# A change to a kernel

A Trainium2 kernel in raw Bass. Each change is traced through the code before it is run; then its result is given, and at the end why.

## The inputs

From the reference program:

~~~python
D_MODEL = 1024
BATCH = 1
SEQ = 1024
DEPTH = 2
DEC_BATCH = 8
DEC_SEQ = 4
PAST_LEN = 2048
PAGE_SIZE = 128
N_A_LAYERS = DEPTH // 2
N_B_LAYERS = DEPTH - N_A_LAYERS
SSM_GROUP = 16
SSM_GROUPS = D_MODEL // SSM_GROUP
SSM_STATE = 64
DT_MIN = 1e-3
DT_MAX = 1e-1
HEAD_DIM = 64
HEADS_PER_BRANCH = D_MODEL // HEAD_DIM
KV_HEADS_PER_BRANCH = 4
Q_PER_KV = HEADS_PER_BRANCH // KV_HEADS_PER_BRANCH
BRANCHES = ((128, 1), (512, 4), (2048, 16))
N_BRANCH = len(BRANCHES)
Q_WIDTH = N_BRANCH * HEADS_PER_BRANCH * HEAD_DIM
KV_WIDTH = N_BRANCH * 2 * KV_HEADS_PER_BRANCH * HEAD_DIM
ATTN_OUT = HEADS_PER_BRANCH * HEAD_DIM
D_FF = 4 * D_MODEL
ROPE_THETA = 10000.0
NORM_EPS = 1e-6
MAX_Q_BLOCK = 128
kernel_name = "yoco_s5_dilated_swa_decode_step"
~~~

The reference program's inputs, by name, type and shape:

~~~text
x_prompt: float32 [1, 1024, 1024]
x_sample: float32 [8, 4, 1024]
cache_kv_w128: float32 [8, 128, 2, 4, 64]
cache_kv_w512: float32 [8, 512, 2, 4, 64]
cache_kv_w2048: float32 [8, 2048, 2, 4, 64]
state_ssm_re: float32 [1, 8, 64, 64]
state_ssm_im: float32 [1, 8, 64, 64]
norm_mix: float32 [2, 1024]
norm_ffn: float32 [2, 1024]
ssm_a_re: float32 [1, 64, 64]
ssm_a_im: float32 [1, 64, 64]
ssm_log_dt: float32 [1, 64]
ssm_b_re: float32 [1, 64, 64, 16]
ssm_b_im: float32 [1, 64, 64, 16]
ssm_c_re: float32 [1, 64, 16, 64]
ssm_c_im: float32 [1, 64, 16, 64]
ssm_d: float32 [1, 1024]
w_glu: float32 [1, 1024, 2048]
kv_norm: float32 [1024]
w_kv: float32 [1024, 1536]
w_q: float32 [1, 1024, 3072]
w_o: float32 [1, 1024, 1024]
w_up: float32 [2, 1024, 4096]
w_down: float32 [2, 4096, 1024]
final_norm: float32 [1024]
~~~

## The kernel

This version passes the check below. Parts that the changes do not touch are left out, as marked.

~~~python
import concourse.bass as bass
from concourse import mybir
from contextlib import ExitStack
F32 = mybir.dt.float32
F32R = mybir.dt.float32r
ACT = mybir.ActivationFunctionType
ALU = mybir.AluOpType
AX = mybir.AxisListType
D = 1024
SEQ = 1024
NS, TS = 8, 4
NSMP = NS * TS
NT = SEQ + NSMP
KT = D // 128
TG, TW = 3, NT // 3
G, PST, GC = 64, 64, 16
NQ = G // 2
L = 8
NCH = SEQ // L
# ... lines 20 to 26 left out
H_AT = 0
RS_AT = H_AT + KT * NT * 4
TMP_AT = RS_AT + NT * 4
SMALL_AT = TMP_AT + 2 * NT * 4
XH_AT = SMALL_AT + 4096
XL_AT = XH_AT + KT * NT * 4
HIDH_AT = XL_AT + KT * NT * 4
HIDL_AT = HIDH_AT + 4 * NT * 4
RAW_AT = HIDL_AT + 4 * NT * 4
WH_AT = RAW_AT + 2 * 8192
# ... lines 37 to 57 left out
class Mem:
    def __init__(self, nc, ctx):
        self.nc, self.used, self.base = nc, [], (nc.sbuf_base + 31) // 32 * 32
        self.norm_signals, self.norms = None, 0
        self.ps = ctx.enter_context(nc.psum_tensor("PS", [128, 8, 512], F32))
        self.h = self.at("H", [128, KT, NT], F32, H_AT)
# ... lines 64 to 70 left out
        self.xl = self.at("XL", [128, KT, NT], F32R, XL_AT)
        self.hidh = self.at("HIDH", [128, 4, NT], F32R, HIDH_AT)
        self.hidl = self.at("HIDL", [128, 4, NT], F32R, HIDL_AT)
        self.raw = self.at("RAW", [128, 2, 2048], F32, RAW_AT)
# ... lines 75 to 80 left out
    def at(self, name, shape, dt, offset):
        return self.nc.alloc_sbuf_tensor_at(name, shape, dt, offset=self.base + offset)
    def dram(self, name, shape):
        return self.nc.dram_tensor(name, shape, F32).ap()
class Ahead:
# ... lines 86 to 89 left out
    def load(self, sp, slot=None):
        for at, dst, src in self.loads:
            if slot is None or at == slot:
                sp.dma_start(dst, src).then_inc(self.w_in[at], 16)
    def hi(self, act, slot=None):
        for s in range(2) if slot is None else (slot,):
            act.wait_ge(self.w_in[s], self.per_slot)
            self.nc.scalar.activation(self.m.wh[:, s, :], self.m.raw[:, s, :], ACT.Copy).then_inc(self.w_hi, 1)
# ... lines 98 to 105 left out
class Norm:
    def __init__(self, nc, m, gain, at, frees=0, sums=0):
        if m.norm_signals is None:
            sig = Signals(m, "nm")
            m.norm_signals = [sig(n) for n in ("x_free", "x_hi", "x_lo", "squared", "gathered", "parts", "summed", "mean", "final")]
        self.x_free, self.x_hi, self.x_lo, self.squared, self.gathered, self.parts, self.summed, self.mean, self.final = m.norm_signals
# ... lines 112 to 116 left out
    def hi(self, act, k):
        scale = 1.0 if self.gain is None else self.m.gain[:, self.gain, k:k + 1]
        self.nc.scalar.activation(self.m.xh[:, k, :], self.m.h[:, k, :], ACT.Copy, scale=scale).then_inc(self.x_hi, 1)
# ... lines 120 to 146 left out
    def sum_up(self, pe, outs):
# ... lines 148 to 152 left out
        mm.then_inc(self.summed, 1)
# ... lines 154 to 177 left out
def mlp_phase(nc, m, block, phase, ahead, norm, free, w_up, w_down, tail):
# ... lines 179 to 181 left out
    sig = Signals(m, phase)
# ... lines 183 to 209 left out
    def _(act):
        def split_hi(c, j):
            act.wait_ge(w_in[j % 2], 16 * (2 * c + j // 2) + 16)
            nc.scalar.activation(m.wh[:, j % 2, :], m.raw[:, j % 2, :], ACT.Copy).then_inc(w_hi, 1)
# ... lines 214 to 232 left out
    def _(dve):
# ... lines 234 to 237 left out
        def mean(part):
            dve.wait_ge(norm.summed, norm.sums + part + 1)
# ... lines 240 to 337 left out
    sig = Signals(m, phase)
# ... lines 339 to 341 left out
def mix_product_phase(nc, m, block, phase, w, gated, ahead, norm, w_next, before=None, ready=None):
    NB = KT if gated else KT // 2
    sig = Signals(m, phase)
# ... lines 345 to 373 left out
    def _(act):
        def split_hi(b2, s):
            act.wait_ge(w_in[s], per_load * b2 + per_load)
            nc.scalar.activation(m.wh[:, s, :], m.raw[:, s, :], ACT.Copy).then_inc(w_hi, 1)
# ... lines 378 to 484 left out
W_AT = XL_AT + 1024
# ... lines 486 to 490 left out
CRI_AT = PW_AT + 2 * 9 * NQ * 4
LAM_AT = CRI_AT + 2 * NQ * GC * 4
SX_AT = LAM_AT + 4 * NQ * 4
WT_AT = SX_AT + 2 * NS * NQ * 4
RSQ_AT = WT_AT + 4 * L * GC * 4
UC = NCH + 2 * NS
SEG = 8
NSEG = NCH // SEG
TWO_PI_INV = 0.15915494309189535
MAGIC = 12582912.0
PI_PARTS = (6.28125, 0.0019340515136718750, 1.2556659146e-06)
PI_MAX = 3.1415925
class S5Mem:
    def __init__(self, m):
        at = m.at
        self.xt = at("XT", [128, L, D], F32, U2_AT)
        self.e = at("E", [128, NQ, 2, 128], F32, EY_AT)
        self.t = at("T", [128, G, 128], F32, EY_AT)
        self.y1 = at("Y1", [128, KT, L, 128], F32, EY_AT)
        self.ur = at("UR", [128, G, L, GC], F32, W_AT)
        self.w = at("W", [128, NQ, 2, L, GC], F32, W_AT)
        self.dgm = [at("DGM0", [32, NQ // 2, GC], F32, XH_AT), at("DGM1", [32, NQ // 2, GC], F32, XL_AT)]
        self.urs = at("URS", [NS, (G + 2) * TS * GC], F32, XS_AT)
        self.xs = at("XS", [128, NCH + 1, 2, NQ], F32, XS_AT)
        self.bblk = at("BBLK", [128, NQ, 2, 32], F32, RAW_AT)
        self.ksb = at("KSB", [128, KT, 128], F32, RAW_AT + 8192)
        self.ysr = at("YSR", [128, KT, TS, 32], F32, XR_AT)
        self.stmp = at("STMP", [128, 2, NS, NQ], F32, WT_AT)
        self.u2 = at("U2", [128, G * UC + 24], F32, U2_AT)
        self.sxt = at("SXT", [NS, TS, D], F32, RAW_AT)
        self.cst = at("CST", [128, 2, 8, PST], F32, XS_AT + 16896)
        self.braw = at("BRAW", [128, 2, NQ, GC], F32, XS_AT + 20992)
        self.arow = at("AROW", [NQ, 3, 128], F32, XS_AT + 25088)
        self.dgr = at("DGR", [NQ, 2, 32], F32, XS_AT + 26624)
        self.ldt = at("LDT", [NQ, 2], F32, XS_AT + 26880)
        self.h0r = at("H0R", [128, 2, 2, 128], F32, XS_AT + 27136)
        self.grow = at("GROW", [1, 2, NQ * GC], F32, XS_AT + 29184)
        self.grows = at("GROWS", [48, 128], F32, XS_AT + 33280)
        self.xr = [at("XR", [128, 2, 512], F32, XR_AT), at("XR2", [128, 2, 512], F32, RAW_AT + 12288)]
        self.pt = at("PT", [128, 2, SEG, NQ], F32, XR_AT + 4096)
        self.strow = at("STROW", [128, 6, 128], F32, XR_AT)
        self.gs = at("GS", [128, KT, NSMP], F32, GS_AT)
        self.pw = at("PW", [128, 2, 9, NQ], F32, PW_AT)
        self.cri = at("CRI", [128, 2, NQ, GC], F32, CRI_AT)
        self.lam = at("LAM", [128, 2, 2, NQ], F32, LAM_AT)
# ... lines 536 to 542 stand in the diff
        self.scr = at("SCR", [128, 32, NQ], F32, H_AT)
        self.et = at("ET", [128, 2, 4, 2, L, GC], F32, H_AT + 4096)
        self.pa = at("PA", [128, 1024], F32, H_AT + 12288)
        self.pb = at("PB", [128, 1024], F32, H_AT + 16384)
        self.bb = at("BB", [128, 2, NQ, GC], F32, H_AT + 20480)
        self.junk = at("JUNK", [128, 2, D], F32, H_AT + 24576)
        self.one = at("ONE", [1, 64], F32, H_AT + 32768)
        self.dgmask = at("DGMASK", [32, GC], F32, H_AT + 33024)
    def xr_of(self, u):
        return self.xr[u % 4 // 2][:, u % 2]
    def states(self, lo):
        return self.xs[:, lo:lo + NCH].rearrange("p (s i) a q -> p s i a q", i=SEG)
    def u2v(self):
        return self.u2[:, 0:G * UC].rearrange("p (g j) -> p g j", j=UC)
    def u2_of(self, g, lo, n):
        return self.u2[:, UC * g + lo:UC * g + lo + n]
def bc(ap, axis, n):
    v = ap.unsqueeze(axis)
    shape = list(v.shape)
    shape[axis] = n
    return v.to_broadcast(shape)
class S5:
    def __init__(self, nc, m, s):
        sig = Signals(m, "s5")
        self.nc, self.m, self.s = nc, m, s
        self.x_in = [sig(f"x_in{i}") for i in range(4)]
        (self.ident_in, self.row_in, self.b_in, self.c_in, self.h_in, self.gain_in, self.g_in, self.smp_in, self.set0) = (
            sig(n) for n in ("ident_in", "row_in", "b_in", "c_in", "h_in", "gain_in", "g_in", "smp_in", "set0"))
        self.dt_row, self.row_t, self.h_t, self.c_t, self.gb_t, self.step_v, self.act_v, self.c_kept, self.params = (
            sig(n) for n in ("dt_row", "row_t", "h_t", "c_t", "gb_t", "step_v", "act_v", "c_kept", "params"))
        self.sq_smp, self.local, self.carried, self.k_out = (sig(n) for n in ("sq_smp", "local", "carried", "k_out"))
        self.squared, self.rs_step, self.root, self.u_rows, self.u_smp, self.u_zero, self.b_zero = (
            sig(n) for n in ("squared", "rs_step", "root", "u_rows", "u_smp", "u_zero", "b_zero"))
        self.u_turned, self.u_kept, self.s_turned, self.us_kept, self.et_ready, self.et_turned, self.e_kept = (
            sig(n) for n in ("u_turned", "u_kept", "s_turned", "us_kept", "et_ready", "et_turned", "e_kept"))
        self.inc_done, self.inc_kept, self.w_ready, self.t_zero = (sig(n) for n in ("inc_done", "inc_kept", "w_ready", "t_zero"))
        self.xr_in = [sig(f"xr_in{b}") for b in range(4)]
# ... lines 580 to 586 stand in the diff
        pe.wait_ge(self.gelu, 2 * k + 2)
        if k:
            pe.wait_ge(self.x_lo, k)
        else:
            pe.wait_ge(self.st_kept, 1)
        for t in range(L):
            mm = self.nc.tensor.transpose(self.m.ps[:, 6 + t // 4, 128 * (t % 4):128 * (t % 4) + 128], self.s.y1[:, k, t, :], self.m.ident[:])
        mm.then_inc(self.y_turned, 1)
def s5_phase(nc, m, block, s, f, a, outs, ahead):
    ps = m.ps
    S = lambda i: s.scr[:, i, :]
    xp = a["x_prompt"][0].rearrange("(p t) d -> p t d", p=128)
    xs_rows = a["x_sample"].rearrange("n t d -> (n t) d")
    UNITS = 2 * (L + 1)
    OWN_KEPT = range(3, KT - 1)
    def unit(u):
        return u % (L + 1), 1 - u // (L + 1)
    def h_rows(u):
        return 128 if unit(u)[0] < L else NSMP
    def set_of(x):
        return slice(TS, TS + L) if x else slice(0, TS)
    def bank4(lo, n):
        return ps[:, lo:lo + n, :].rearrange("p b n -> p (b n)")
    def y_view(k, r):
        return s.y1[:, k].rearrange("p t (x r c) -> p r x t c", r=2, c=GC)[:, r]
    @block.sync
    def _(sp):
        sp.dma_start(m.ident[:], a["c_ident"]).then_inc(f.ident_in, 16)
        for i, n in enumerate(("re", "im")):
            sp.dma_start(s.arow[:, i, :], a["ssm_a_" + n][0].rearrange("(q r) p -> q (r p)", r=2)).then_inc(f.row_in, 16)
        sp.dma_start(s.ldt[:], a["ssm_log_dt"][0].rearrange("(q r) -> q r", r=2)).then_inc(f.row_in, 16)
        for i, n in enumerate(("ssm_d", "norm_mix")):
            sp.dma_start(s.dgr[:, i, :], a[n][0].rearrange("(q x) -> q x", x=32)).then_inc(f.row_in, 16)
        sp.dma_start(s.sxt[:], a["x_sample"]).then_inc(f.smp_in, 16)
        for t in range(L):
            sp.dma_start(s.xt[:, t, :], xp[:, t, :]).then_inc(f.x_in[t // 2], 16)
        sp.wait_ge(f.t_zero, 1)
        sp.wait_ge(f.k_kept, 4)
        tv = s.t[:].rearrange("p (m x r) n -> p m x r n", x=4, r=2)
        for t in range(L):
# ... lines 627 to 632 stand in the diff
        sp.wait_ge(f.st_kept, 1)
        for i in range(2):
            sp.dma_start(outs[8 + i].rearrange("a b (q r) p -> (a b q) (r p)", r=2), s.strow[0:NQ, i, :]).then_inc(f.st_out, 16)
            ov = outs[10 + i].rearrange("a n (q r) p -> (a n q) (r p)", r=2)
            for j in range(2):
                sp.dma_start(ov[128 * j:128 * j + 128, :], s.strow[:, 2 + 2 * i + j, :]).then_inc(f.st_out, 16)
        sp.wait_ge(f.st_out, 96)
    @block.gpsimd
    def _(pool):
        pool.dma_start(s.grow[:], a["norm_mix"][0:1].rearrange("l (q r c) -> l r q c", r=2, c=GC)).then_inc(f.g_in, 16)
        for i, n in enumerate(("re", "im")):
            pool.dma_start(s.braw[:, i], a["ssm_b_" + n][0].rearrange("(q r) p c -> (r p) q c", r=2)).then_inc(f.b_in, 16)
        for i, n in enumerate(("re", "im")):
            pool.dma_start(s.cst[:, i], a["ssm_c_" + n][0].rearrange("(b g) c p -> (g c) b p", g=8)).then_inc(f.c_in, 16)
        for i, n in enumerate(("re", "im")):
            hv = a["state_ssm_" + n][0].rearrange("n (q r) p -> (n q) (r p)", r=2)
            pool.dma_start(s.h0r[:, i], hv.rearrange("(j x) y -> x j y", j=2)).then_inc(f.h_in, 16)
        for i, n in enumerate(("norm_mix", "norm_ffn")):
            pool.dma_start(s.grows[16 * i:16 * i + 16, :], a[n].rearrange("l (k p) -> (l k) p", p=128)).then_inc(f.gain_in, 16)
        pool.dma_start(s.grows[32:40, :], a["kv_norm"].rearrange("(k p) -> k p", p=128)).then_inc(f.gain_in, 16)
        pool.dma_start(s.grows[40:48, :], a["final_norm"].rearrange("(k p) -> k p", p=128)).then_inc(f.gain_in, 16)
        step = Chain(pool, f.rs_step)
        for x in range(2):
            rs = s.rsq[:, :, set_of(x)]
            if x == 0:
                pool.wait_ge(f.sq_smp, TS)
            else:
                pool.wait_ge(f.squared, L)
            step(nc.gpsimd.tensor_scalar(rs[:, 0], rs[:, 0], 1.0 / D, EPS, ALU.mult, ALU.add))
            pool.wait_ge(f.root, 2 * x + 2)
            step(nc.gpsimd.tensor_tensor(rs[:, 2], rs[:, 3], rs[:, 3], ALU.mult))
            step(nc.gpsimd.tensor_tensor(rs[:, 2], rs[:, 2], rs[:, 0], ALU.mult))
            step(nc.gpsimd.tensor_scalar(rs[:, 2], rs[:, 2], -0.5, 1.5, ALU.mult, ALU.add))
            step(nc.gpsimd.tensor_tensor(rs[:, 1], rs[:, 3], rs[:, 2], ALU.mult))
        pool.wait_ge(f.u_smp, TS)
        nc.gpsimd.memset(s.bblk[:], 0.0).then_inc(f.b_zero, 1)
        pool.wait_ge(f.b_zero, 1)
        pool.wait_ge(f.u_rows, L)
# ... lines 671 to 673 left out
        def load_x(u):
            t, half = unit(u)
            src = xp[:, t, :] if t < L else xs_rows
            pool.dma_start(s.xr_of(u)[0:h_rows(u), :], src[:, 512 * half:512 * half + 512]).then_inc(f.xr_in[u % 4], 16)
# ... lines 678 to 680 left out
        pool.wait_ge(f.inc_done, NQ)
        nc.gpsimd.memset(s.t[:], 0.0).then_inc(f.t_zero, 1)
        pool.wait_ge(f.t_zero, 1)
        pool.wait_ge(f.inc_kept, NQ // 2)
# ... lines 685 to 693 left out
        for u in range(4, UNITS):
            pool.wait_ge(f.h_turned, u - 3)
            load_x(u)
    @block.scalar
    def _(act):
# ... lines 699 to 711 left out
        def scale_samples():
            act.wait_ge(f.rs_step, 5)
            us = s.urs[:, TS * GC:TS * GC + G * TS * GC].rearrange("n (g t c) -> n g t c", t=TS, c=GC)
            for t in range(TS):
                nc.scalar.activation(us[:, :, t, :], s.sxt[:, t, :].rearrange("p (g c) -> p g c", c=GC), ACT.Copy,
                                     scale=s.rsq[0:NS, 1, t:t + 1]).then_inc(f.u_smp, 1)
        def scale_rows(lo, n):
            for t in range(lo, lo + n):
                nc.scalar.activation(s.ur[:, :, t, :], s.xt[:, t, :].rearrange("p (g c) -> p g c", c=GC), ACT.Copy,
                                     scale=s.rsq[:, 1, TS + t:TS + t + 1]).then_inc(f.u_rows, 1)
        def keep_e(ch):
            act.wait_ge(f.et_turned, ch + 1)
            nc.scalar.activation(s.e[:, 4 * ch:4 * ch + 4].rearrange("p q i s -> p (q i s)"), bank4(6, 2), ACT.Copy).then_inc(f.e_kept, 1)
        def keep_u(b):
            act.wait_ge(f.u_turned, b + 1)
            nc.scalar.activation(s.u2v()[:, 4 * b:4 * b + 4, 0:NCH], ps[:, b % 4, :].rearrange("p (g j) -> p g j", j=NCH),
                                 ACT.Copy).then_inc(f.u_kept, 1)
        def keep_sample():
# ... lines 730 to 732 left out
            nc.scalar.activation(s.u2v()[64:128, :, NCH:NCH + NS], v[64:128], ACT.Copy)
            nc.scalar.activation(s.u2v()[0:64, 0:G - 1, NCH + NS:UC], v[0:64, 1:G], ACT.Copy)
            nc.scalar.activation(s.u2v()[0:64, G - 1, NCH + NS:UC], ps[0:64, 5, 0:NS], ACT.Copy).then_inc(f.us_kept, 1)
        def keep_increments(p):
# ... lines 737 to 739 left out
            nc.scalar.activation(s.xs[:, 1:NCH + 1, :, 2 * p:2 * p + 2], v[:, 0:NCH], ACT.Copy)
            nc.scalar.activation(s.sx[:, :, :, 2 * p:2 * p + 2].rearrange("p i n q -> p n i q"), v[:, NCH:NCH + NS],
                                 ACT.Copy).then_inc(f.inc_kept, 1)
# ... lines 743 to 746 left out
        act.wait_ge(f.step_v, 9)
        nc.scalar.activation(S(8), S(7), ACT.Sin).then_inc(f.act_v, 1)
        nc.scalar.activation(S(9), S(7), ACT.Sin, scale=0.5).then_inc(f.act_v, 1)
        for t in range(4):
            square(t)
        root(0)
        for t in range(4, L):
            square(t)
        act.wait_ge(f.c_t, 1)
        for r, half in enumerate((slice(0, 64), slice(64, 128))):
            for i in range(2):
                src = ps[half, 2 + 2 * i:4 + 2 * i, :].rearrange("p b (q r c) -> p (b q) r c", r=2, c=GC)[:, :, r, :]
                nc.scalar.activation(s.cri[half, i], src, ACT.Copy, scale=-1.0 if i else 1.0).then_inc(f.c_kept, 1)
        act.wait_ge(f.h_t, 1)
        nc.scalar.activation(s.h0[:].rearrange("p i n q -> p (i n q)"), ps[:, 1, :], ACT.Copy)
        nc.scalar.activation(m.gain[:].rearrange("p a k -> p (a k)")[:, 0:48], ps[:, 7, 0:48], ACT.Copy).then_inc(f.c_kept, 1)
        root(1)
        scale_samples()
        keep_e(0)
        act.wait_ge(f.rs_step, 10)
        scale_rows(0, 3)
        keep_e(1)
        scale_rows(3, 3)
        keep_e(2)
        scale_rows(6, 2)
        keep_e(3)
        act.wait_ge(f.u_rows, L)
        for ch in range(4):
            for b in range(4 * ch, 4 * ch + 4):
                keep_u(b)
            keep_e(4 + ch)
            if ch == 0:
                keep_sample()
        for p in range(16):
            keep_increments(p)
        for b in range(4):
            act.wait_ge(f.k_done, b + 1)
            nc.scalar.activation(s.ksb[:, 2 * b:2 * b + 2].rearrange("p m n -> p (m n)"),
                                 ps[:, 4 + b % 2, 0:256], ACT.Copy).then_inc(f.k_kept, 1)
# ... lines 786 to 810 stand in the diff
                                 ps[:, 6 + r, :].rearrange("p (k t c) -> p k t c", k=KT, c=GC),
                                 ACT.Gelu_apprx_tanh).then_inc(f.ys_rows, 1)
        act.wait_ge(f.ys_turned, 1)
        nc.scalar.activation(s.gs[:].rearrange("p k (n t) -> p k t n", t=TS),
                             bank4(6, 2).rearrange("p (k t x) -> p k t x", k=KT, t=TS)[:, :, :, 0:NS], ACT.Copy).then_inc(f.ys_kept, 1)
        ahead.hi(act, 0)
        act.wait_ge(f.ys_kept, 1)
        for k in range(KT + 1):
            if k == 6:
                ahead.hi(act, 1)
            if k < KT:
                for r in range(2):
                    if k in OWN_KEPT:
                        act.wait_ge(f.summed, 2 * (k - OWN_KEPT[0]) + r + 1)
                        src = y_view(k, r)
                    else:
                        act.wait_ge(f.y_done, k + 1)
                        src = ps[:, 2 * (k % 3) + r, :].rearrange("p (x t c) -> p x t c", x=4, c=GC)
                    nc.scalar.activation(y_view(k, r), src, ACT.Gelu_apprx_tanh).then_inc(f.gelu, 1)
            if k:
                act.wait_ge(f.y_turned, k)
                nc.scalar.activation(m.xh[:, k - 1, SEQ:NT], s.gs[:, k - 1], ACT.Copy)
                nc.scalar.activation(m.xh[:, k - 1, 0:SEQ], bank4(6, 2), ACT.Copy).then_inc(f.x_hi, 1)
    @block.vector
    def _(dve):
        step = Chain(dve, f.step_v)
        nc.vector.memset(m.eps[:], EPS)
        nc.vector.memset(s.one[:], 1.0)
        nc.vector.memset(s.rsq[:, 0, 0:TS], 1.0).then_inc(f.set0, 1)
        nc.vector.memset(s.junk[:, 0, 0:128], 1.0).then_inc(f.set0, 1)
        dve.wait_ge(f.set0, 2)
        nc.vector.tensor_copy(m.ones[:], s.junk[:, 0, 0:128]).then_inc(f.set0, 1)
        nc.vector.memset(s.pw[:, 0, 0, :], 1.0)
        nc.vector.memset(s.pw[:, 1, 0, :], 0.0)
        nc.vector.memset(s.urs[:, 0:TS * GC], 0.0)
        nc.vector.memset(s.urs[:, (G + 1) * TS * GC:(G + 2) * TS * GC], 0.0)
        dve.wait_ge(f.row_in, 80)
        nc.vector.tensor_copy(s.arow[:, 2, :].rearrange("q (r p) -> q r p", r=2), bc(s.ldt[:], 2, PST))
        nc.vector.tensor_tensor(s.dgr[:, 0, :], s.dgr[:, 0, :], s.dgr[:, 1, :], ALU.mult).then_inc(f.dt_row, 1)
        dve.wait_ge(f.ident_in, 16)
        nc.vector.tensor_tensor(s.dgmask[:], m.ident[0:32, 0:GC], m.ident[0:32, GC:2 * GC], ALU.add).then_inc(f.set0, 1)
# ... lines 852 to 864 left out
        for i in range(2):
            nc.vector.tensor_tensor(s.dgm[i][:], bc(s.dgmask[:], 1, NQ // 2), bc(ps[0:32, 0, 96 + 16 * i:112 + 16 * i], 2, GC), ALU.mult)
# ... lines 867 to 874 left out
        for i in range(2):
            b_ready = nc.vector.tensor_tensor(s.braw[:, i], s.braw[:, i], ps[:, 6, :].rearrange("p (q c) -> p q c", c=GC), ALU.mult)
# ... lines 877 to 896 left out
        zr, zi = bc(S(13), 2, GC), bc(S(14), 2, GC)
        qa, qb = s.pa[:, 0:512].rearrange("p (q c) -> p q c", c=GC), s.pb[:, 0:512].rearrange("p (q c) -> p q c", c=GC)
# ... lines 899 to 914 left out
        def make_e(ch):
            qs = slice(4 * ch, 4 * ch + 4)
            v = lambda ap: ap[:, 0:512].rearrange("p (n x y) -> p n x y", n=4, x=L)
            pwr = [bc(s.pw[:, i, 7::-1, qs].rearrange("p t q -> p q t"), 3, GC) for i in range(2)]
            bv = [bc(s.bb[:, i, qs, :], 2, L) for i in range(2)]
            for i, (x, y, op) in enumerate(((0, 1, ALU.subtract), (1, 0, ALU.add))):
                nc.vector.tensor_tensor(v(s.pa), pwr[0], bv[x], ALU.mult)
                step(nc.vector.tensor_tensor(v(s.pb), pwr[1], bv[y], ALU.mult))
                if i == 0 and ch >= 2:
                    dve.wait_ge(f.et_turned, ch - 1)
                ins = nc.vector.tensor_tensor(s.et[:, ch % 2, :, i], v(s.pa), v(s.pb), op)
                if i == 0:
                    step(ins)
            ins.then_inc(f.et_ready, 1)
            dve.wait_ge(f.et_ready, ch + 1)
        for ch in range(8):
            make_e(ch)
        dve.wait_ge(f.b_zero, 1)
        for r in range(2):
            half = slice(64 * r, 64 * r + 64)
            nc.vector.tensor_copy(s.bblk[half, :, :, 16 * r:16 * r + 16], s.bb[half].rearrange("p i q c -> p q i c")).then_inc(f.params, 1)
        dve.wait_ge(f.c_kept, 5)
        dve.wait_ge(f.u_turned, 16)
        for ch in range(4):
            qs = slice(8 * ch, 8 * ch + 8)
            v = lambda ap: ap[:].rearrange("p (q t c) -> p q t c", q=8, t=L)
            pv = [bc(s.pw[:, i, 1:9, qs].rearrange("p t q -> p q t"), 3, GC) for i in range(2)]
            cr, nci = (bc(s.cri[:, i, qs, :], 2, L) for i in range(2))
            for i, (x, z, op) in enumerate(((cr, nci, ALU.add), (nci, cr, ALU.subtract))):
                nc.vector.tensor_tensor(v(s.pa), pv[0], x, ALU.mult)
                step(nc.vector.tensor_tensor(v(s.pb), pv[1], z, ALU.mult))
                ins = nc.vector.tensor_tensor(s.w[:, qs, i], v(s.pa), v(s.pb), op)
                if i == 0:
                    step(ins)
            ins.then_inc(f.w_ready, 1)
            dve.wait_ge(f.w_ready, ch + 1)
        for i in range(2):
            nc.vector.tensor_copy(s.pt[:, i, 0, :], s.pw[:, i, 8, :])
            nc.vector.tensor_copy(s.lam[:, 0, i], s.pw[:, 0, 8, :])
        nc.vector.tensor_copy(s.lam[:, 1, 0], s.pw[:, 1, 8, :])
        step(nc.vector.tensor_scalar(s.lam[:, 1, 1], s.pw[:, 1, 8, :], -1.0, None, ALU.mult))
# ... lines 956 to 967 stand in the diff
            lam = bc(s.lam[:].rearrange("p b a q -> p b (a q)"), 1, NSEG)
            step(nc.vector.tensor_tensor(tt[:].rearrange("p s b a q -> p s b (a q)"), lam, x, ALU.mult))
            step(nc.vector.tensor_tensor(after[:, :, i], after[:, :, i], tt[:, :, 0], ALU.add))
            ins = nc.vector.tensor_tensor(after[:, :, i], after[:, :, i], tt[:, :, 1, ::-1], ALU.add)
            if i < SEG - 1:
                step(ins)
        ins.then_inc(f.local, 1)
        dve.wait_ge(f.local, 1)
        dve.wait_ge(f.s_state, 1)
        for j in range(SEG, NCH, SEG):
            step(nc.vector.tensor_tensor(s.ct[:], s.lam_seg[:], bc(s.xs[:, j], 1, 2), ALU.mult))
            step(nc.vector.tensor_tensor(s.xs[:, j + SEG], s.xs[:, j + SEG], s.ct[:, 0], ALU.add))
            ins = nc.vector.tensor_tensor(s.xs[:, j + SEG], s.xs[:, j + SEG], s.ct[:, 1, ::-1], ALU.add)
            if j < NCH - SEG:
                step(ins)
        ins.then_inc(f.carried, 1)
        def keep_states():
            dve.wait_ge(f.st_t, 1)
            dve.wait_ge(f.h_kept, UNITS)
            nc.vector.tensor_copy(s.strow[0:NQ, 0:2, :].rearrange("p i n -> p (i n)"), ps[0:NQ, 6, 0:256])
            nc.vector.tensor_copy(s.strow[:, 2:6, :].rearrange("p i n -> p (i n)"), ps[:, 7, :]).then_inc(f.st_kept, 1)
        def low(k):
            dve.wait_ge(f.x_hi, k + 1)
            nc.vector.tensor_tensor(m.xl[:, k, SEQ:NT], s.gs[:, k], f32(m.xh[:, k, SEQ:NT]), ALU.subtract)
            nc.vector.tensor_tensor(m.xl[:, k, 0:SEQ], bank4(6, 2), f32(m.xh[:, k, 0:SEQ]), ALU.subtract).then_inc(f.x_lo, 1)
            if k == 3 or k == 6:
                ahead.lo(dve, k // 6)
        def sum_own(k):
            dve.wait_ge(f.y_done, k + 1)
            for r in range(2):
                v = ps[:, 2 * (k % 3) + r, :].rearrange("p (x t c) -> p x t c", x=4, c=GC)
                nc.vector.tensor_tensor(y_view(k, r), v, y_view(k, r), ALU.add).then_inc(f.summed, 1)
        dve.wait_ge(f.carried, 1)
        dve.wait_ge(f.k_out, 1024)
        dve.wait_ge(f.h_turned, UNITS)
        for half in range(2):
            qs = slice(NQ // 2 * half, NQ // 2 * half + NQ // 2)
            for part, (lo, n) in enumerate(((0, SEG // 2), (SEG // 2, SEG // 2 - 1))):
                c0, c1 = (s.cc[j][:, :, 0:n] for j in range(2))
                carry = [bc(s.states(0)[:, 1:NSEG, 0, j, qs], 2, n) for j in range(2)]
                pw = [bc(s.pt[:, j, lo:lo + n, qs], 1, NSEG - 1) for j in range(2)]
                for j, op in enumerate((ALU.subtract, ALU.add)):
                    x = after[:, 1:NSEG, lo:lo + n, j, qs]
# ... lines 1011 to 1014 left out
                    if part and j:
                        ins.then_inc(f.scanned, 1)
                        dve.wait_ge(f.scanned, half + 1)
                    else:
                        step(ins)
                    if half and not part and not j:
                        keep_states()
                    if half and part and not j:
                        low(0)
        for k in range(1, KT):
            if k + 1 in OWN_KEPT:
# ... lines 1026 to 1028 left out
    def _(pe):
# ... lines 1030 to 1032 left out
        for i in range(3):
            tr(ps[:, 0, 32 * i:32 * i + 32], s.arow[:, i, :], m.ident[0:NQ, 0:NQ])
        tr(ps[0:32, 0, 96:128], s.dgr[:, 0, :], m.ident[0:NQ, 0:NQ]).then_inc(f.row_t, 1)
# ... lines 1036 to 1063 left out
        def turn_u(b):
            if b == 0:
                pe.wait_ge(f.u_rows, L)
# ... lines 1067 to 1101 left out
        pe.wait_ge(f.params, 2)
        for b in range(4):
            pe.wait_ge(f.w_ready, b + 1)
            if b >= 2:
                pe.wait_ge(f.k_kept, b - 1)
            for mq in range(2 * b, 2 * b + 2):
                col = 128 * (mq % 2)
                out = [ps[32 * x:32 * x + 32, 4 + b % 2, col:col + 128] for x in range(4)]
                for i in range(2):
                    for x in range(4):
                        q = 4 * mq + x
                        nc.tensor.matmul(out[x][:, 0:GC], s.bblk[:, q, i, :], s.cri[:, i, q, :], start=(i == 0), stop=False)
                for x in range(4):
                    q = 4 * mq + x
                    nc.tensor.matmul(out[x][:, 0:GC], m.ident[0:32, 0:32], s.dgm[q // 16][:, q % 16, :], start=False, stop=True)
                for i in range(2):
                    for x in range(4):
                        q = 4 * mq + x
                        mm = nc.tensor.matmul(out[x][:, GC:128], s.bblk[:, q, i, :], s.w[:, q, i, 0:L - 1, :].rearrange("p t c -> p (t c)"),
                                              start=(i == 0), stop=(i == 1))
            mm.then_inc(f.k_done, 1)
        def sample_out(k, x, r, n):
            return ps[32 * x:32 * x + n, 6 + r, 64 * k:64 * k + 64]
        def turn_x(u):
            n = h_rows(u)
            pe.wait_ge(f.xr_in[u % 4], 16 * (u // 4 + 1))
            if u >= 4:
                pe.wait_ge(f.h_kept, u - 3)
            else:
                pe.wait_ge(f.inc_kept, NQ // 2)
            for k in range(4):
                mm = tr(ps[:, u % 4, 128 * k:128 * k + n], s.xr_of(u)[0:n, 128 * k:128 * k + 128], m.ident[0:n, 0:n])
            mm.then_inc(f.h_turned, 1)
        def take_u(k):
            if k in OWN_KEPT:
                if k - 3 in OWN_KEPT:
                    pe.wait_ge(f.own_kept, 2 * (k - 3 - OWN_KEPT[0]) + 2)
            elif k > 3:
                pe.wait_ge(f.summed, 2 * (k - 3 - OWN_KEPT[0]) + 2)
            for j in range(8):
                g = 8 * k + j
# ... lines 1143 to 1152 stand in the diff
                for x in range(4):
                    g = 8 * k + 2 * x + r
# ... lines 1155 to 1163 stand in the diff
                    for x in range(4):
                        half, q = slice(64 * r, 64 * r + 64), 4 * k + x
# ... lines 1166 to 1172 stand in the diff
        for k in range(KT):
            for t in range(TS):
                for x in range(4):
                    rows = slice(32 * x, 32 * x + 32)
                    c = 128 * (k % 4) + 32 * t
                    mm = nc.tensor.matmul(ps[rows, 6 + k // 4, c:c + 32], s.ysr[rows, k, t, :], m.ident[rows, rows],
                                          start=True, stop=True)
        mm.then_inc(f.ys_turned, 1)
        pe.wait_ge(f.carried, 1)
        pe.wait_ge(f.s_state, 1)
        pe.wait_ge(f.ys_kept, 1)
        for i in range(2):
            tr(ps[0:NQ, 6, 128 * i:128 * i + 128], s.xs[:, NCH, i, :], m.ident[:])
            for j in range(2):
                mm = tr(ps[:, 7, 128 * (2 * i + j):128 * (2 * i + j) + 128],
                        s.sx[:, i, 4 * j:4 * j + 4, :].rearrange("p n q -> p (n q)"), m.ident[:])
        mm.then_inc(f.st_t, 1)
        for k in range(KT):
            pe.wait_ge(f.scanned, k // 4 + 1)
            if k in OWN_KEPT:
                if k - 3 in OWN_KEPT:
                    pe.wait_ge(f.summed, 2 * (k - 3 - OWN_KEPT[0]) + 2)
                else:
                    pe.wait_ge(f.gelu, 2 * k - 4)
            for x in range(4):
                for i in range(2):
                    for r in range(2):
                        half, q = slice(64 * r, 64 * r + 64), 4 * k + x
                        mm = nc.tensor.matmul(ps[:, 2 * (k % 3) + r, 128 * x:128 * x + 128], s.xs[half, 0:NCH, i, q],
                                              s.w[half, q, i].rearrange("p t c -> p (t c)"),
                                              start=(k in OWN_KEPT and x == 0 and i == 0), stop=(x == 3 and i == 1))
            mm.then_inc(f.y_done, 1)
            if k:
                f.turn_y(pe, k - 1)
                if k + 1 < KT and k + 1 not in OWN_KEPT and k + 1 > 2:
                    take_u(k + 1)
        f.turn_y(pe, KT - 1)
RO = 4
# ... lines 1211 to 1214 left out
class AttnMem:
    def __init__(self, m):
        at = m.at
        self.qt = at("QT", [128, 2, 2, SEQ], F32, H_AT)
        self.pts = at("PTS", [128, 2, 4, 256], F32, H_AT + 16384)
        self.ssb = at("SSB", [128, 2, 4, 256], F32, H_AT + 24576)
        self.mx = at("MX", [128, 2, 4], F32, H_AT + 32768)
        self.kvs = at("KVS", [128, 2, NSMP], F32, H_AT + 32800)
        self.sout = at("SOUT", [32, HD], F32, H_AT + 33056)
        self.ot = at("OT", [128, RO, 2, 128], F32, H_AT + 33344)
        self.ob = at("OB", [128, 2, SEQ], F32, H_AT + 37440)
        self.ml3 = at("ML3", [128, 2, NTT, 2, 4], F32, H_AT + 45632)
# ... lines 1227 to 1231 left out
        self.raw = at("ARAW", [128, 2, KT, 128], F32, RAW_AT)
        self.wh = at("AWH", [128, 2, KT, 128], F32R, RAW_AT + 8192)
        self.wl = at("AWL", [128, 2, KT, 128], F32R, RAW_AT + 16384)
        self.rope = at("ROPE", [128, 2, NT], F32, RAW_AT + 24576)
        self.qa = at("QA", [128, 2, NT], F32, RAW_AT + 33024)
        self.qb0 = at("QB0", [128, NT], F32, RAW_AT + 41472)
        self.rsv = at("RSV", [128, NT], F32, RAW_AT + 45696)
# ... lines 1239 to 1252 left out
        self.kvr = ([at(f"KVR{i}", [128, 4, 512], F32, XH_AT + a) for i, a in enumerate((0, 8192, 16896, 25344))]
                    + [at(f"KVR{4 + i}", [128, 4, 512], F32, XL_AT + 8192 * i) for i in range(3)]
                    + [at("KVR7", [128, 4, 512], F32, HIDH_AT)]
                    + [at(f"KVR{8 + i}", [128, 4, 512], F32, RAW_AT + 8192 * i) for i in range(2)]
                    + [at(f"KVR{10 + i}", [128, 4, 512], F32, H_AT + 8192 * i) for i in range(3)])
        self.kt0 = at("KT0", [128, 2, 4, 2, 128], F32, RAW_AT + 40960)
        self.kt = [at("KT1", [128, 4, 2, 2, 128], F32, XL_AT + 24576), at("KT2", [128, 4, 2, 2, 128], F32, HIDH_AT + 8192)]
        self.osb = at("OSB", [128, 2, 256], F32, HIDH_AT + 16384)
        self.smask = at("SMASK", [128, 2, 480], F32, HIDH_AT + 18432)
        self.qbl = at("QBL", [128, 3, 2, NSMP, 32], F32, RAW_AT + 16384)
        self.snt = at("SNT", [96, NSMP * 16 + 16], F32, HIDH_AT + 22272)
        self.ss = at("SS", [128, 2, 480], F32, H_AT + 24576)
        self.spr = at("SPR", [128, 2, 480], F32, H_AT + 28416)
        self.sst = at("SST", [128, 4, 8], F32, H_AT + 32256)
        self.spt = at("SPT", [128, 2, 4, 128], F32, H_AT + 33344)
# ... lines 1268 to 1309 left out
class ColTiles:
# ... lines 1311 to 1331 left out
    def hi(self, act, c):
        act.wait_ge(self.w_g, c + 1)
        self.nc.scalar.activation(self.s.wh[:, c % 2], self.s.raw[:, c % 2], ACT.Copy).then_inc(self.w_hi, 1)
# ... lines 1335 to 1369 left out
class Mixing:
# ... lines 1371 to 1373 left out
        sig = Signals(m, "mi")
# ... lines 1375 to 1455 left out
    def act_keep(self, act, g, src):
        if g:
            act.wait_ge(self.ct_out, 16 * g)
        self.nc.scalar.activation(self.s.ct[:], src, ACT.Copy).then_inc(self.kept, 1)
# ... lines 1460 to 1483 left out
    def act_rows(self, act, g):
# ... lines 1485 to 1487 left out
        self.nc.scalar.activation(self.s.cr[:], self.s.cr_raw[:], ACT.Copy).then_inc(self.row_hi, 1)
# ... lines 1489 to 1581 left out
class SampleKeys:
    def __init__(self, nc, m, s):
        sig = Signals(m, "sk")
# ... lines 1585 to 1601 left out
        ps = self.m.ps
# ... lines 1603 to 1617 left out
    def keep_act(self, act, c):
        act.wait_ge(self.turned, c + 1)
        dst, src = self.place(c)
        self.nc.scalar.activation(dst, src, ACT.Copy).then_inc(self.kept[0], 1)
# ... lines 1622 to 1636 left out
def attention_phase(nc, m, block, s, a, outs, w, norm, mlp, mix, keys_s):
    ps = m.ps
# ... lines 1639 to 1649 left out
    sig = Signals(m, "at")
# ... lines 1651 to 1661 left out
    def _(sp):
# ... lines 1663 to 1669 left out
        for c in range(36):
# ... lines 1671 to 1680 left out
            for half in range(1 if kind == 0 else 2):
                for x in range(2):
                    p = 64 * half + 32 * x
                    q = 64 * half + 32 * (1 - x)
# ... lines 1685 to 1740 left out
    def _(act):
        def keep(i):
# ... lines 1743 to 1745 left out
            if kind == "vt":
# ... lines 1747 to 1749 left out
                nc.scalar.activation(s.v[:, n % 3].rearrange("p t e -> p (t e)"), ps[:, i % 3, :], ACT.Copy).then_inc(kept, 1)
            elif kind == "kt":
# ... lines 1752 to 1754 left out
                nc.scalar.activation(s.kout[:].rearrange("p t e -> p (t e)")[:, 0:w_], ps[:, i % 3, 0:w_], ACT.Copy).then_inc(kept, 1)
            elif kind == "st":
# ... lines 1757 to 1760 left out
                nc.scalar.activation(s.vn[32 * b:32 * b + 32, 64 * g:64 * g + 64], ps[0:32, i % 3, 64:128], ACT.Copy)
                nc.scalar.activation(s.sout[:], ps[0:32, i % 3, 0:64], ACT.Copy).then_inc(kept, 1)
            else:
# ... lines 1764 to 1768 left out
                nc.scalar.activation(s.qa[:, c % 2, lo:lo + k], ps[:, i % 3, 0:k], ACT.Copy).then_inc(kept, 1)
# ... lines 1770 to 1783 left out
        def keep_p(u):
# ... lines 1785 to 1789 left out
            nc.scalar.activation(s.pts[:, u % 2, 0:2, 0:k], ps[:, 5, :].rearrange("p (r n) -> p r n", r=2)[:, :, 0:k],
                                 ACT.Copy).then_inc(p_kept0, 1)
        def keep_o(u):
# ... lines 1793 to 1795 left out
            nc.scalar.activation(s.ot[:, u % RO].rearrange("p j q -> p (j q)"), ps[:, 7, 0:256], ACT.Copy).then_inc(o_kept, 1)
# ... lines 1797 to 1822 left out
    def _(dve):
# ... lines 1824 to 1847 left out
        def rotate(c):
# ... lines 1849 to 1875 left out
            else:
                for half in range(2):
                    nc.vector.tensor_tensor(by_tile(s.ktd[64 * half:64 * half + 64, n % 3], b, 1), xa, xb, ALU.add)
# ... lines 1879 to 1916 left out
        dve.wait_ge(norm.summed, norm.sums + 1)
# ... lines 1918 to 1940 left out
    def _(pe):
# ... lines 1942 to 1975 left out
        def score(u):
# ... lines 1977 to 1983 left out
            for r in range(4):
                half = slice(64 * (r % 2), 64 * (r % 2) + 64)
                mm = nc.tensor.matmul(ps[:, 3 + r % 2, 256 * (r // 2):256 * (r // 2) + 128 * kn],
                                      s.qt[half, n % 2, r // 2, 128 * t:128 * t + 128],
                                      s.ktd[half, n % 3, k0:k0 + 128 * kn], start=True, stop=True)
# ... lines 1989 to 2036 left out
def sample_phase(nc, m, block, s, a, mix, wo, keys_s):
    ps = m.ps
    sig = Signals(m, "sm")
# ... lines 2040 to 2112 left out
    def _(act):
# ... lines 2114 to 2120 left out
        def keep_o(u):
# ... lines 2122 to 2124 left out
            nc.scalar.activation(s.osb[:, u % 2, :], ps[:, 6 if u < 7 else 3, 0:256], ACT.Copy).then_inc(kept_o, 1)
        act.wait_ge(new_made, 1)
        nc.scalar.activation(s.snt[:, 0:16 * NSMP], ps[0:96, 4, :], ACT.Copy).then_inc(new_kept, 1)
        mix.act_rows(act, 2)
        for u in range(8):
# ... lines 2130 to 2145 left out
            nc.scalar.activation(s.spt[:, u % 2, 0:3, :], ps[:, 5, 0:384].rearrange("p (b n) -> p b n", b=3), ACT.Copy)
            nc.scalar.activation(s.spt[0:96, u % 2, 3, :], ps[0:96, 5, 384:512], ACT.Copy).then_inc(kept_p, 1)
# ... lines 2148 to 2160 left out
        for k in range(KT):
# ... lines 2162 to 2165 left out
            nc.scalar.activation(m.xl[:, k, 0:SEQ], result(k), ACT.Copy).then_inc(x_hi, 1)
# ... lines 2167 to 2169 left out
        nc.scalar.activation(m.xl[:, :, SEQ:NT], s.at_s[:], ACT.Copy).then_inc(s_hi, 1)
# ... lines 2171 to 2353 left out
def final_phase(nc, m, block, outs, tail):
    ps, norm, yf = m.ps, tail.norm, tail.yf
    sig = Signals(m, "fin")
    rows_made, turned, kept0, kept1, root, f_step, y_out = (sig(n) for n in (
        "rows_made", "turned", "kept0", "kept1", "root", "f_step", "y_out"))
    yr = m.at("YR", [128, 9, D], F32, XL_AT)
# ... lines 2360 to 2388 left out
    def _(act):
# ... lines 2390 to 2394 left out
        for t in range(9):
            n = rows(t)
            act.wait_ge(turned, t + 1)
            nc.scalar.activation(yr[0:n, t, 0:512], ps[0:n, 2 * (t % 3), :], ACT.Copy, scale=fs[0:n, 5, t:t + 1]).then_inc(kept0, 1)
# ... lines 2399 to 2430 left out
        s5, at = S5Mem(m), AttnMem(m)
# ... lines 2432 to 2494 left out
~~~

## The check

Each version is built for the chip and then run in the instruction-level simulator with its race detector on. The run must end, and the outputs must be finite and agree with the reference within bounds. A version can fail by a data race, a semaphore race, a deadlock, NaN or inf, wrong values, a read of memory that it has not written, or a refusal by the build. The simulator fills memory that was never written with NaN and refuses most reads of bytes that still belong to an earlier tile.

## Change 1, to the kernel above

~~~diff
--- before.py
+++ after.py
@@ -536,7 +536,7 @@
         self.sx = at("SX", [128, 2, NS, NQ], F32, SX_AT)
         self.rsq = at("RSQ", [128, 4, TS + L], F32, RSQ_AT)
         self.lam_seg = at("LAM_SEG", [128, 2, 2, NQ], F32, SMALL_AT + 1312)
-        self.xtmp = at("XTMP", [128, NSEG, 2, 2, NQ], F32, H_AT + 4096)
+        self.xtmp = at("XTMP", [128, NSEG, 2, 2, NQ], F32, RAW_AT)
         self.ct = at("CT", [128, 2, 2, NQ], F32, WT_AT)
         self.cc = [at(f"C{i}", [128, NSEG - 1, SEG // 2, NQ // 2], F32, RAW_AT + 8192 + 4096 * i) for i in range(2)]
         self.h0 = at("H0", [128, 2, NS, NQ], F32, SMALL_AT + 1824)
@@ -580,7 +580,7 @@
         self.h_turned, self.h_kept, self.k_done, self.k_kept = (sig(n) for n in ("h_turned", "h_kept", "k_done", "k_kept"))
         self.ys_done, self.ys_rows, self.ys_turned, self.ys_kept, self.s_state = (
             sig(n) for n in ("ys_done", "ys_rows", "ys_turned", "ys_kept", "s_state"))
-        self.own_done, self.own_kept, self.summed = sig("own_done"), sig("own_kept"), sig("summed")
+        self.own_done, self.own_kept, self.summed, self.tables = sig("own_done"), sig("own_kept"), sig("summed"), sig("tables")
         self.scanned, self.st_t, self.st_kept, self.st_out, self.y_done, self.gelu, self.y_turned, self.x_hi, self.x_lo = (
             sig(n) for n in ("scanned", "st_t", "st_kept", "st_out", "y_done", "gelu", "y_turned", "x_hi", "x_lo"))
     def turn_y(self, pe, k):
@@ -627,6 +627,7 @@
             for x in range(4):
                 sp.dma_start(tv[GC * t:GC * t + GC, :, x, 0, GC * t:128],
                              s.ksb[32 * x:32 * x + 16, :, 0:128 - GC * t]).then_inc(f.k_out, 16)
+        sp.wait_ge(f.local, 1)
         ahead.load(sp, 0)
         sp.wait_ge(f.scanned, 2)
         ahead.load(sp, 1)
@@ -786,25 +787,30 @@
         act.wait_ge(f.t_zero, 1)
         act.wait_ge(f.k_kept, 4)
         tv = s.t[:].rearrange("p (m x r) n -> p m x r n", x=4, r=2)
+        def keep_h(u):
+            t, half = unit(u)
+            if u == 0:
+                act.wait_ge(f.params, 2)
+                act.wait_ge(f.w_ready, 4)
+            if u == UNITS // 2:
+                act.wait_ge(f.tables, 1)
+            act.wait_ge(f.h_turned, u + 1)
+            n = h_rows(u)
+            nc.scalar.activation(m.h[:, 4 * half:4 * half + 4, 128 * t:128 * t + n],
+                                 ps[:, u % 4, :].rearrange("p (k c) -> p k c", k=4)[:, :, 0:n], ACT.Copy).then_inc(f.h_kept, 1)
         for t in range(L):
             for x in range(4):
                 act.dma_start(tv[GC * t:GC * t + GC, :, x, 1, GC * t:128],
                               s.ksb[32 * x + 16:32 * x + 32, :, 0:128 - GC * t]).then_inc(f.k_out, 16)
-        act.wait_ge(f.params, 2)
-        act.wait_ge(f.w_ready, 4)
-        for u in range(UNITS):
-            t, half = unit(u)
-            if u == UNITS // 2:
-                for k in OWN_KEPT:
-                    act.wait_ge(f.own_done, k - OWN_KEPT[0] + 1)
-                    for r in range(2):
-                        nc.scalar.activation(y_view(k, r), ps[:, 2 * (k % 3) + r, :].rearrange("p (x t c) -> p x t c", x=4, c=GC),
-                                             ACT.Copy).then_inc(f.own_kept, 1)
-                act.wait_ge(f.local, 1)
-            act.wait_ge(f.h_turned, u + 1)
-            n = h_rows(u)
-            nc.scalar.activation(m.h[:, 4 * half:4 * half + 4, 128 * t:128 * t + n],
-                                 ps[:, u % 4, :].rearrange("p (k c) -> p k c", k=4)[:, :, 0:n], ACT.Copy).then_inc(f.h_kept, 1)
+            for u in range(2 * t, 2 * t + 2):
+                keep_h(u)
+        for u in range(2 * L, UNITS):
+            keep_h(u)
+        for k in OWN_KEPT:
+            act.wait_ge(f.own_done, k - OWN_KEPT[0] + 1)
+            for r in range(2):
+                nc.scalar.activation(y_view(k, r), ps[:, 2 * (k % 3) + r, :].rearrange("p (x t c) -> p x t c", x=4, c=GC),
+                                     ACT.Copy).then_inc(f.own_kept, 1)
         act.wait_ge(f.ys_done, 1)
         for r in range(2):
             nc.scalar.activation(s.ysr[:, :, :, GC * r:GC * r + GC],
@@ -956,12 +962,13 @@
         for n in (1, 2, 4):
             powers(s.pt, 0, n)
         for i in range(2):
-            nc.vector.tensor_copy(s.lam_seg[:, 0, i], s.pt[:, 0, SEG - 1, :])
+            nc.vector.tensor_copy(s.lam_seg[:, 0, i], s.pt[:, 0, SEG - 1, :]).then_inc(f.tables, 1)
         nc.vector.tensor_copy(s.lam_seg[:, 1, 0], s.pt[:, 1, SEG - 1, :])
         step(nc.vector.tensor_scalar(s.lam_seg[:, 1, 1], s.pt[:, 1, SEG - 1, :], -1.0, None, ALU.mult))
         dve.wait_ge(f.s_turned, 1)
         step(nc.vector.memset(s.xs[:, 0], 0.0))
         dve.wait_ge(f.inc_kept, NQ // 2)
+        dve.wait_ge(f.k_done, 4)
         after, tt = s.states(1), s.xtmp
         for i in range(1, SEG):
             x = bc(after[:, :, i - 1].rearrange("p s a q -> p s (a q)"), 2, 2)
@@ -1143,10 +1150,10 @@
                 mm = nc.tensor.matmul(ps[:, 2 * (k % 3) + j % 2, 128 * (j // 2):128 * (j // 2) + 128], s.u2_of(g, 0, NCH), s.t[:, g, :],
                                       start=(j < 2), stop=(k in OWN_KEPT and j >= 6))
             return mm
-        for u in range(UNITS // 2):
+        for u in range(UNITS):
             turn_x(u)
         pe.wait_ge(f.k_out, 1024)
-        pe.wait_ge(f.h_kept, UNITS // 2)
+        pe.wait_ge(f.h_kept, UNITS)
         pe.wait_ge(f.k_kept, 4)
         for k in range(KT):
             for r in range(2):
@@ -1155,9 +1162,6 @@
                     nc.tensor.matmul(sample_out(k, x, r, 32), s.u2_of(g, NCH + NS, 32), s.t[:, g, 0:64], start=(k == 0), stop=False)
         for k in OWN_KEPT:
             take_u(k).then_inc(f.own_done, 1)
-        pe.wait_ge(f.own_kept, 2 * len(OWN_KEPT))
-        for u in range(UNITS // 2, UNITS):
-            turn_x(u)
         for k in range(KT):
             for i in range(2):
                 for r in range(2):
@@ -1166,7 +1170,7 @@
                         mm = nc.tensor.matmul(sample_out(k, x, r, NS), s.h0[half, i, :, q], s.w[half, q, i, 0:TS, :].rearrange("p t c -> p (t c)"),
                                          start=False, stop=(k == KT - 1 and i == 1))
         mm.then_inc(f.ys_done, 1)
-        pe.wait_ge(f.h_kept, UNITS)
+        pe.wait_ge(f.own_kept, 2 * len(OWN_KEPT))
         for k in range(3):
             take_u(k)
         pe.wait_ge(f.ys_rows, 2)
~~~

### Trace

1. The hunks in order.
 - `xtmp`: moves from `H_AT + 4096` to `RAW_AT`, still [128,16,2,2,32] F32.
 - Signals: new semaphore `tables`.
 - SP: `sp.wait_ge(f.local, 1)` before `ahead.load(sp, 0)`.
 - ACT: new `keep_h(u)`, interleaved two per `t` with the 32 `k_out` DMAs. Units 16 and 17 follow, then the OWN_KEPT copies. The mid-loop wait on `local` becomes `tables` at u=9.
 - DVE: the `lam_seg[:, 0, i]` copies increment `tables`. A `k_done` 4 wait precedes the scan.
 - PE: all 18 `turn_x` come first, then `h_kept` 18. The second `turn_x` loop and its `own_kept` wait go. `own_kept` 8 replaces `h_kept` 18 before `take_u(0..2)`.

2. `xtmp` bytes. Size is 16·2·2·32·4 = 8192, so RAW_AT+0..8192. Tenants there are `sxt` (TS·D·4 = 16384 bytes on 8 partitions), `bblk` (32·2·32·4 = 8192) and `raw` slot 0 (2048·4 = 8192). `ksb` and `cc` start at +8192, XR2 at +12288; none meets `xtmp`.
 - Could DVE overwrite `sxt` or `bblk` too early? Pool's `bblk` memset waits `u_smp` TS, after the last `sxt` read. DVE waits `b_zero` and writes `bblk` itself. PE reads `bblk` in the `k_done` blocks, and `dve.wait_ge(f.k_done, 4)` precedes the first `tt` write. The increment sits on the last matmul of b=3; the Trainium skill's TensorE page says matmuls start and complete in program order, so all `bblk` reads are finished.
 - XR2's loads into +12288 are untouched by this.

3. Could the weight load overwrite `xtmp` while the scan runs? SP now waits `local` 1. That increment sits on the last add of i=7, which reads `tt[:, :, 1, ::-1]`; the earlier reader of `tt` in that trip is stepped. Slot 1 (+8192) still waits `scanned` 2, after the last `cc` use. The load is ordered.

4. H bytes under `keep_h`. `unit(u)` gives half 1 for u=0..8, k=4..7, bytes 16896..33792. Half 0 is u=9..17, bytes 0..16896.
 - Half 1 covers part of `pb` (16384..20480), `bb`, `junk`, `one` and `dgmask`. Its waits `params` 2 and `w_ready` 4 moved inside `if u == 0` and still precede every write; the order against those tenants is as before.
 - Half 0 covers `scr` (0..4096), `et` (4096..12288), `pa` (12288..16384) and the first 512 bytes of `pb`. ACT has itself done `keep_e(0..7)`, each behind `et_turned`, so PE's reads of `et` are over.

5. Is `tables` a sufficient replacement for `local`? The old `local` wait guarded `xtmp` at 4096..12288, now elsewhere. What remains is scratch used by `powers`. The body of `powers` is left out. The `lam_seg[:, 0, i]` copy reads `pt` row 7, which the last call, `powers(s.pt, 0, 4)`, produces, and the DVE queue is FIFO, so the first copy's completion lies behind that work. After it, DVE touches, among others, `lam_seg` (SMALL), `xs`, `xtmp` (RAW), `ct` (WT) and `cc` (RAW), and nothing in H among this phase's printed lines.

6. Two increments reach `tables` while the wait asks for 1. Can different increments satisfy it? Both come from one FIFO engine in program order, so the i=0 copy always supplies 1; the second only makes the value 2. Nothing clears it in this phase.

7. Deadlock on ACT against PE. ACT reaches the DMAs after `k_kept` 4, so `w_ready` 4 has already happened, since `k_done` 4 needs it. At t=0 four DMAs are issued, then `keep_h(0)` waits `h_turned` 1. PE runs `turn_x(0)` once `inc_kept` is 16 and `xr_in[0]` is 16, with no `k_out` wait before it. At t=4, u=8 and 9: u=9 waits `tables`, which DVE reaches from `w_ready` 4 with no printed wait on ACT or PE between. At t=7, u=14 and 15; then 16 and 17. PE's `turn_x(17)` waits `h_kept` 14 and `xr_in[1]` 16·5 = 80; units 1, 5, 9, 13, 17 make five loads. Pool's load of 17 waits `h_turned` 14. The cycle closes without any `k_out` dependence.

8. `k_out`: SP issues 32·16 = 512 and ACT 512, so 1024 is reachable. ACT's last DMA precedes `keep_h(14)`, which needs only `h_turned` 15, so PE cannot be stuck on `k_out` at that point. SP's new wait comes after its 32 DMAs. `local` needs `s_turned`, `inc_kept` and `k_done` 4, none of which needs SP's weight load.

9. PSUM banks. `turn_x(u)` writes bank u%4. For u≥4, `h_kept` u-3 means ACT read unit u-4. After the 18, `h_kept` 18 frees banks 0..3 and `k_kept` 4 frees 4 and 5. `take_u(3)` uses 0,1; `take_u(4)` 2,3; `take_u(5)` 4,5. `take_u(6)` reuses 0,1 behind `own_kept` 2. ACT's own copies come after all `keep_h`, and their `own_done` 1..4 arrive in order. PE's sample matmuls use banks 6 and 7 only. Then `own_kept` 8 covers ACT's reads of all six banks before `take_u(0)`.

10. Which waits went with the removed PE block? `own_kept` 8 protected banks 0..3 from the second `turn_x` loop; those units now run before `take_u(3)`. The removed late `h_kept` 18 is subsumed by the earlier one.

11. `y1` lies over `t` (both 32768 bytes at EY_AT); `y1[:, k]` covers groups 8k..8k+7. ACT writing `y1[3]` needs PE done with groups 24..31: the sample matmuls over every `t` group come before `take_u(3)`, and `own_done` is on that take's last matmul. `take_u(0..2)` and `take_u(7)` use groups 0..23 and 56..63, which OWN_KEPT leaves alone.

12. XR area. `ysr` and `strow` share XR_AT with units 0 and 1 mod 4; ACT writes `ysr` after `h_turned` 18, and `pt` is at +4096, outside both. `cc[1]` overlaps XR2, guarded by `dve.wait_ge(f.h_turned, UNITS)`; `cc[0]` overlaps `ksb`, guarded by `k_out` 1024. On `xr_in[b]`, load u+4 waits for `turn_x(u)`, which itself waited for load u, so two loads never share a count in flight.

13. The extra semaphore uses one of the 256 on the core, of which some are reserved; the total cannot be formed from the printed lines.

14. Weighing: no place followed leads to a failure. The riskiest new access is the half-0 `m.h` write running beside the scan, closed by `xtmp` leaving H and `act.wait_ge(f.tables, 1)`; next is `xtmp` over `bblk`, closed by `k_done` 4. What is left open is the hidden scratch of `powers` and Pool's left-out lines. The forecast is a pass.

Verdict before the run: it passes the check (chance of passing: 88 in 100).

### Result

The version passed the check. It also gave the right result on a Trainium2 chip.

## Why change 1 passed

A near version failed with a data race:

~~~text
RaceCondition: Single-core race (core 0)
WRITE(XTMP_98) without proper synchronization with prior op READ(W_68) which is PE instruction #380, but this WRITE is only synchronized with PE instructions through #364.
Prior Instruction I-1629 :  PE Matmult out=[dt.float32@PS_set+395280:[[4096, 32], [1, 112]]] in=[dt.float32@W_68_set+768:[[8192, 128], [1, 112]], dt.float32@BBLK_73_set+192:[[2048, 128], [1, 32]]] start_tensor_calc=True stop_tensor_calc=False tile_size=(128, 32) tile_position=(0, 96) 
[cut]
~~~

From that version to this one:

~~~diff
--- before.py
+++ after.py
@@ -537,5 +537,5 @@
         self.rsq = at("RSQ", [128, 4, TS + L], F32, RSQ_AT)
         self.lam_seg = at("LAM_SEG", [128, 2, 2, NQ], F32, SMALL_AT + 1312)
-        self.xtmp = at("XTMP", [128, NSEG, 2, 2, NQ], F32, XL_AT + 4096)
+        self.xtmp = at("XTMP", [128, NSEG, 2, 2, NQ], F32, RAW_AT)
         self.ct = at("CT", [128, 2, 2, NQ], F32, WT_AT)
         self.cc = [at(f"C{i}", [128, NSEG - 1, SEG // 2, NQ // 2], F32, RAW_AT + 8192 + 4096 * i) for i in range(2)]
@@ -628,4 +628,5 @@
                 sp.dma_start(tv[GC * t:GC * t + GC, :, x, 0, GC * t:128],
                              s.ksb[32 * x:32 * x + 16, :, 0:128 - GC * t]).then_inc(f.k_out, 16)
+        sp.wait_ge(f.local, 1)
         ahead.load(sp, 0)
         sp.wait_ge(f.scanned, 2)
@@ -968,4 +969,5 @@
         step(nc.vector.memset(s.xs[:, 0], 0.0))
         dve.wait_ge(f.inc_kept, NQ // 2)
+        dve.wait_ge(f.k_done, 4)
         after, tt = s.states(1), s.xtmp
         for i in range(1, SEG):
~~~

`xtmp` holds 16·2·2·32·4 = 8192 bytes. At `RAW_AT` it covers exactly `bblk`, which PE reads as an operand in the four `k_done` blocks. DVE's other waits there, `s_turned` and `inc_kept`, do not reach those matmuls. The line that keeps it right is `dve.wait_ge(f.k_done, 4)`: the increment sits on each block's last matmul, and the Trainium skill's TensorE page has matmuls complete in program order.

The near version lacked that wait and put `xtmp` at `XL_AT + 4096`. `W_AT = XL_AT + 1024`, so `xtmp` began 3072 bytes into `w`, at q=3 (1024 bytes per q). The message names that operand: `W_68_set+768` elements is q=3, i=0, and `BBLK_73_set+192` is the same q. The DVE write was ordered only through PE #364, while the read is #380.

The wait alone would not have rescued that address. `xtmp` would still overwrite q=3 to 10 of `w`, which the later sample and `y_done` matmuls read (not run). At `RAW_AT` without the wait, the same matmuls' `bblk` read would likely race (not run). The rule comes from the message: a write needs order after every prior reader of its bytes.

The trace in hindsight. The forecast was right. Step 2 decided it: it put `bblk` under the moved `xtmp` and closed the PE reads with `k_done` 4, the ordering the near version's message shows missing. Recounted: 512 + 512 = 1024 for `k_out`, 16·5 = 80 for `xr_in[1]`, half 0 at bytes 0..16896 of H, `own_kept` 8 for four takes.

Step 5 rested on the left-out body of `powers`, and step 13 on a semaphore total that is not printed. The run reports no race or deadlock from either. It also settles the left-out Pool lines that step 14 names as harmless in the simulator, and the chip run gave the right result.

To carry over. When a scratch buffer moves onto another tensor's bytes, list every engine that still reads or writes the old tenant, matmul operands included, and find what orders the new writer after each one's last such access, as the wait on `k_done` does here. Also check that no later instruction still needs the old contents.
